# Forward pass of attention and gated-recurrence layers with feed-forward blocks

A Trainium2 kernel in raw Bass, and a series of changes to it. Each change is traced through the code, then its result is given.

The kernel streams weights in units through four slots: the sync queue loads `raw`, ACT writes the rounded high part to `wh`, DVE writes the remainder to `wl`, and PE forms each product from three matmuls. `landed`, `wh_ready` and `w_ready` carry each unit through those steps, and the freed counts passed to `high` keep a slot from being rewritten before PE has read it. In the recurrent layer, blocks 0 to 3 alternate between two halves of `gr`, `gi`, `gw` and `gm`: ACT computes the sigmoids, exponentials, tangents and roots, Pool and DVE the elementwise products, and DVE the scans. Sums and gated outputs gather in `ys`, which is split into high and low parts for the output projection. All order between engines comes from hand-placed semaphore counts.

## The inputs

The reference program's inputs, by name, type and shape:

~~~text
x: float32 [1, 256, 1024]
meta_tokens: float32 [16, 1024]
norm_gains: float32 [2, 6, 1024]
ffn_w_in: float32 [2, 2, 1024, 5632]
ffn_w_out: float32 [2, 2, 2816, 1024]
attn_w_qkv: float32 [1, 1024, 1536]
attn_q_gain: float32 [1, 64]
attn_k_gain: float32 [1, 64]
attn_w_o: float32 [1, 1024, 1024]
rec_w_in: float32 [1, 1024, 2048]
rec_conv_w: float32 [1, 4, 1024]
rec_conv_b: float32 [1, 1024]
rec_gate_w: float32 [1, 2, 2, 4, 256, 256]
rec_gate_b: float32 [1, 2, 2, 1024]
rec_lambda: float32 [1, 2, 1024]
rec_w_out: float32 [1, 1024, 1024]
~~~

## The kernel

This version passes the check below. Parts that the changes do not touch are left out, as marked.

~~~python
from contextlib import ExitStack
import numpy as np
import concourse.bass as bass
from concourse import mybir
ALU = mybir.AluOpType
ACT = mybir.ActivationFunctionType
F32 = mybir.dt.float32
F32R = mybir.dt.float32r
AX_X = mybir.AxisListType.X
P = 128
D = 1024
KC = D // P
SEQ = 256
META = 16
L = SEQ + META
FF = 2816
FC = FF // P
HD = 64
NKV = 4
GROUP = 4
QT_N = D // P
KT_N = NKV * HD // P
QKT = KT_N + QT_N
CONVW = 4
CONVL = 2
NB = 4
GRID_W = 64
THETA = 10000.0
EPS = 1e-6
WEIGHT_SLOTS = 4
UNIT_TILES = 16
OUT_K = (6, 6, 5, 5)
TOK = [(0, P), (P, P), (2 * P, L - 2 * P)]
KT = 96
KTOK = [0, KT, L - KT]
OVERLAP = 2 * KT - KTOK[2]
FFN_IN_UNITS = FC
FFN_OUT_UNITS = 4 * len(OUT_K)
FFN_UNITS = FFN_IN_UNITS + FFN_OUT_UNITS
U_QKV = FFN_UNITS
U_WO = U_QKV + 6
U_FFN = [0, U_WO + 4, U_WO + 4 + FFN_UNITS, 0]
U_REC = U_FFN[2] + FFN_UNITS
REC_ORDER = ["x0", "x1", "e0", "g0", "g1", "x2", "x3", "e1", "g2", "g3", "e2", "e3"]
U_ROUT = U_REC + len(REC_ORDER)
U_FFN[3] = U_ROUT + 4
UNITS = U_FFN[3] + FFN_UNITS
GAIN = lambda layer, i, c: (layer * 6 + i) * KC + c
V_CONVW, V_CONVB, V_GATEB, V_LAM, V_QG, V_KG = 0, 32, 40, 72, 88, 89
VB = 90
C_ID, C_ONES, C_BONES, C_ROT, C_COS, C_SIN = 0, P, P + 1, P + 3, 2 * P + 3, 2 * P + 3 + L
C_N = 2 * P + 3 + 2 * L
NPROJ = 6
TILES_S = 9
# ... lines 55 to 77 left out
def build(nc, x, meta, gains, ffn_in, ffn_out, w_qkv, q_gain, k_gain, w_o, rec_in, conv_w, conv_b,
          gate_w, gate_b, lam, rec_out, consts, out):
    ctx = ExitStack()
    with ctx:
        def sb(name, shape, dt=F32):
            return ctx.enter_context(nc.sbuf_tensor(name, shape, dt))
        def sem(name):
            return ctx.enter_context(nc.semaphore(name))
        h = sb("h", [P, KC, L])
        xh, xl = sb("xh", [P, KC, L], F32R), sb("xl", [P, KC, L], F32R)
        raw = sb("raw", [P, WEIGHT_SLOTS, UNIT_TILES * P])
        wh = sb("wh", [P, WEIGHT_SLOTS, UNIT_TILES * P], F32R)
        wl = sb("wl", [P, WEIGHT_SLOTS, UNIT_TILES * P], F32R)
        mg = sb("mg", [P, KC, L])
# ... lines 92 to 115 left out
        with nc.sbuf_tensor("ah", [P, FC, L], F32R) as ah, nc.sbuf_tensor("al", [P, FC, L], F32R) as al:
            pass
        with nc.sbuf_tensor("tok_in", [P, 3, D], F32) as tok_in, nc.sbuf_tensor("vrow", [96, 2, P], F32) as vrow, \
                nc.sbuf_tensor("tok_out", [P, 2, D], F32) as tok_out:
            pass
        with nc.sbuf_tensor("qt", [P, QT_N, L], F32) as qt, nc.sbuf_tensor("kd", [P, NKV, L], F32) as kd, \
                nc.sbuf_tensor("vt", [KT, 3, NKV * HD], F32) as vt, nc.sbuf_tensor("pt", [KT, 2, 3, GROUP, L], F32) as pt:
            pass
        with nc.sbuf_tensor("xch", [P, 2, 2, L], F32R) as xch, nc.sbuf_tensor("xcl", [P, 2, 2, L], F32R) as xcl, \
                nc.sbuf_tensor("xc", [P, 2, 2, L], F32) as xc, nc.sbuf_tensor("gr", [P, 2, 2, 2, L], F32) as gr, \
                nc.sbuf_tensor("gi", [P, 2, 2, 2, L], F32) as gi, nc.sbuf_tensor("gw", [P, 2, 2, 2, L], F32) as gw, \
                nc.sbuf_tensor("gm", [P, 2, 2, 2, L], F32) as gm:
            pass
        ctx.enter_context(nc.sbuf_tensor("region", [P, 2 * FC * L], F32))
        bank = [ctx.enter_context(nc.psum_tensor(f"bank{i}", [P, 512], F32)) for i in range(8)]
        SUM_POST, SUM_PRE = bank[6], bank[7]
        SC = 384
        QSUM, ROTB, QSCALE = bank[5], bank[6], bank[7]
        S_BANK = (bank[0], bank[1], bank[6], bank[7])
# ... lines 135 to 142 left out
        ys = tmp
        s_in, s_vec = sem("gains_landed"), sem("vectors_landed")
        table_loaded, warm_set = sem("table_loaded"), sem("warm_set")
        s_rope = sem("rotary_tables_landed")
        s_xin = sem("tokens_landed")
        landed = [sem(f"landed{i}") for i in range(WEIGHT_SLOTS)]
        wh_ready, w_ready, out_unit_used = sem("wh_ready"), sem("w_ready"), sem("out_unit_used")
        vecs_t, x_trans = sem("vecs_transposed"), sem("x_transposed")
        lam_a, lam_v = sem("lambda_act"), sem("lambda_dve")
        h_ready, xh_ready, x_ready = sem("h_ready"), sem("xh_ready"), sem("x_ready")
        hsq_ready, hacc_step, pre_sum, pre_root, rc_ready, r_spread, r_ready = (sem(n) for n in (
            "hsq_ready", "hacc_step", "pre_sum", "pre_root", "rc_ready", "r_spread", "r_ready"))
        gu_done, gate_scaled, silu_done, up_scaled, a_full, ah_ready, a_ready = (sem(n) for n in (
            "gu_done", "gate_scaled", "silu_done", "up_scaled", "a_full", "ah_ready", "a_ready"))
        proj_done, sq_ready, mg_ready, acc_step, post_sum, post_root, rt_ready, rt_spread, mg_scaled = (sem(n) for n in (
            "proj_done", "sq_ready", "mg_ready", "acc_step", "post_sum", "post_root", "rt_ready", "rt_spread", "mg_scaled"))
        qk_done, q_squared, q_gained, q_sum, q_step, q_root, q_rot, q_cos, q_sin, q_roped, q_spread, q_final = (sem(n) for n in (
            "qk_done", "q_squared", "q_gained", "q_sum", "q_step", "q_root", "q_rot", "q_cos", "q_sin", "q_roped", "q_spread", "q_final"))
        v_done, rsq_ready, v_ready, k_dup = (sem(n) for n in ("v_done", "rsq_ready", "v_ready", "k_dup"))
        s_done, nmax_ready, p_exp, p_inv, p_norm, t_done, pt_even, pt_odd, pv_done, oh_ready, o_ready = (sem(n) for n in (
            "s_done", "nmax_ready", "p_exp", "p_inv", "p_norm", "t_done", "pt_even", "pt_odd", "pv_done", "oh_ready", "o_ready"))
        xr_done, pad_zero, xr_scaled, conv_step, xch_ready, xcl_ready = (sem(n) for n in (
            "xr_done", "pad_zero", "xr_scaled", "conv_step", "xch_ready", "xcl_ready"))
        g_done, sig_done, exp_done, tanh_done, rec_step, root_done, ix_done, b_done, scan_done, ysum_done = (sem(n) for n in (
            "g_done", "sig_done", "exp_done", "tanh_done", "rec_step", "root_done", "ix_done", "b_done", "scan_done", "ysum_done"))
        e_done, e_scaled, gelu_done, y_full, yh_ready, y_ready = (sem(n) for n in (
            "e_done", "e_scaled", "gelu_done", "y_full", "yh_ready", "y_ready"))
        out_t, s_out = sem("out_transposed"), sem("out_stored")
        out_copied = [sem("out_copied0"), sem("out_copied1")]
        vec_ready = sem("vec_ready")
        landed_at, count = [], [0] * WEIGHT_SLOTS
        for u in range(UNITS):
            gates = U_REC <= u < U_ROUT and REC_ORDER[u - U_REC][0] == "g"
            count[u % WEIGHT_SLOTS] += 64 if gates else 16
            landed_at.append(count[u % WEIGHT_SLOTS])
        def slot(u):
            return u % WEIGHT_SLOTS
        def y_part(high, c):
            if c < 4:
                return (xch if high else xcl)[:, c // 2, c % 2, :]
            return (xh if high else xl)[:, c, :]
        FFN_OF_PROJ = {0: 0, 2: 1, 3: 2, 5: 3}
        X_OF_FFN = (0, 2, 3, 5)
        PRE_GAIN = [(0, 0), (0, 2), (0, 4), (1, 0), (1, 2), (1, 4)]
        POST_GAIN = [(0, 1), (0, 3), (0, 5), (1, 1), (1, 3), (1, 5)]
        PROJ_BANKS = {n: ((4, 5), (0, 1), (0, 1), (2, 3)) if n in FFN_OF_PROJ else ((0, 1), (2, 3), (4, 5), (0, 1)) for n in range(NPROJ)}
        PROJ_T0 = [META if n >= 4 else 0 for n in range(NPROJ)]
        FFN_T0 = [0, 0, 0, META]
        ACC = 8
        def turned_tile(a):
            j, t = divmod(a, TILES_S)
            src = bank[2 + a % 2][0:KT, 0:3 * P]
# ... lines 195 to 198 left out
        def ffn_banks(m):
            return {0: (0, 1), 1: (2, 3), 2: (4, 5)}.get(m, (2, 3) if m % 2 == 0 else (0, 1))
        REC_BANKS = {"x0": bank[0:2], "x1": bank[2:4], "e0": bank[4:6], "x2": bank[2:4], "x3": bank[4:6],
                     "e1": bank[2:4], "e2": bank[4:6], "e3": bank[2:4]}
        GATE_BANKS = (bank[0], bank[1], bank[6], bank[7])
        block = ctx.enter_context(nc.Block())
        @block.sync
        def _(sp):
            def load(u, it, kn, src):
                if u >= WEIGHT_SLOTS:
                    sp.wait_ge(w_ready, u - WEIGHT_SLOTS + 1 + WEIGHT_SLOTS * it)
                dst = raw[:, slot(u), 0:kn * 256].rearrange("p (k c) -> p k c", k=kn)
                sp.dma_start(dst, src).then_inc(landed[slot(u)], 16)
            def ffn(n):
                u0 = U_FFN[n]
                vin = ffn_in[n // 2, n % 2].rearrange("(k p) c -> p k c", p=P)
                vout = ffn_out[n // 2, n % 2].rearrange("(k p) c -> p k c", p=P)
                def pair(u, it, col):
                    load(u, it, KC, vin[:, :, bass.ds(col, 256)])
                    load(u + 1, it, KC, vin[:, :, bass.ds(col + FF, 256)])
# ... lines 219 to 253 left out
            for j, what in enumerate(REC_ORDER):
                n, u = int(what[1]), U_REC + j
                if what[0] == "g":
                    sp.wait_ge(w_ready, u - WEIGHT_SLOTS + 1)
                    dst = raw[:, slot(u), :].rearrange("p (g k c) -> p g k c", g=4, k=2)
                    for g in range(4):
                        sp.dma_start(dst[:, g], gate_w[g // 2, g % 2, n].rearrange("(k p) c -> p k c", p=P)).then_inc(landed[slot(u)], 16)
                else:
                    c0 = (D if what[0] == "x" else 0) + 256 * n
                    load(u, 0, KC, v[:, :, c0:c0 + 256])
            v = rec_out.rearrange("(k p) c -> p k c", p=P)
            for j in range(4):
                load(U_ROUT + j, 0, KC, v[:, :, 256 * j:256 * j + 256])
            ffn(3)
            for t in range(2):
# ... lines 269 to 272 left out
        def _(pe):
            def product(dst, u, tile, mh, ml, first, last):
                a = wh[:, slot(u), tile * P:(tile + 1) * P]
                b = wl[:, slot(u), tile * P:(tile + 1) * P]
                pe.matmul(dst, b, mh, start=first, stop=False)
                pe.matmul(dst, a, ml, start=False, stop=False)
                return pe.matmul(dst, a, mh, start=False, stop=last)
# ... lines 280 to 286 left out
            def mean_of_h(n):
                pe.wait_ge(hacc_step, 8 * n + 8)
                for c, a in enumerate(KTOK):
                    last = pe.matmul(SUM_PRE[0:KT, SC + c:SC + c + 1], hacc[:, a:a + KT], mean_w, start=True, stop=True)
                last.then_inc(pre_sum, 1)
            def spread_r(n):
                pe.wait_ge(rc_ready, n + 1)
                spread(SUM_PRE, rc_pre).then_inc(r_spread, 1)
# ... lines 295 to 322 left out
                def pair(p, it):
                    for j in range(2):
                        m = 2 * p + j
                        before = {2: None, 3: f0, 4: f0 + 1}.get(m, f0 + m - 2)
                        mtile(u0 + 2 * p, it, j, ffn_banks(m), f0 + m, before)
# ... lines 328 to 409 left out
                def rotate(t):
                    pe.wait_ge(q_gained, t + 1)
                    if t:
                        pe.wait_ge(q_sin, t)
                    pe.matmul(ROTB[:, 0:L], rotm, qp[:, t % 2, :], start=True, stop=True).then_inc(q_rot, 1)
                def spread_scale(t):
                    pe.wait_ge(q_step, 3 * t + 3)
                    if t:
                        pe.wait_ge(q_final, t)
                    spread(QSCALE, hs[:, t].rearrange("p c g -> p (c g)"), 2).then_inc(q_spread, 1)
# ... lines 420 to 457 left out
                def turned(a):
                    pe.wait_ge(pt_odd if a % 2 else pt_even, a // 2 + 1)
# ... lines 460 to 494 left out
            def recurrent():
# ... lines 496 to 507 left out
                for j, what in enumerate(REC_ORDER[2:], 2):
                    n, u = int(what[1]), U_REC + j
                    pe.wait_ge(w_ready, u + 1)
                    if what[0] == "g":
                        pe.wait_ge(xcl_ready, 2 * n + 2)
                        for o in range(8 * n, 8 * n + 8):
# ... lines 514 to 516 left out
                            for k in range(2):
                                last = product(GATE_BANKS[o % 4][:, 0:L], u, (g * 2 + k) * 2 + m,
                                               xch[:, n % 2, k, :], xcl[:, n % 2, k, :], k == 0, k == 1)
                            last.then_inc(g_done, 1)
                    else:
                        x_part = what[0] == "x"
# ... lines 523 to 559 left out
        def _(act):
            def high(u, it, kn=KC, freed=None):
                act.wait_ge(landed[slot(u)], landed_at[u] + 16 * it)
                if freed is not None:
                    act.wait_ge(*freed)
                act.activation(wh[:, slot(u), 0:kn * 256], raw[:, slot(u), 0:kn * 256], ACT.Copy).then_inc(wh_ready, 1)
            def x_high(n, c):
                t0 = PROJ_T0[n - 1] if n else 0
                g = GAIN(*PRE_GAIN[n], c)
                act.wait_ge(h_ready, 8 * n + c + 1)
                act.activation(xh[:, c, t0:L], h[:, c, t0:L], ACT.Copy, scale=vec_a[:, g:g + 1]).then_inc(xh_ready, 1)
            def h_square(n, c):
                t0 = PROJ_T0[n - 1] if n else 0
                if 8 * n + c >= 2:
                    act.wait_ge(hacc_step, 8 * n + c - 1)
                act.activation(sqh[:, c % 2, t0:L], h[:, c, t0:L], ACT.Square).then_inc(hsq_ready, 1)
            def make_x(n):
                for c in range(KC):
                    x_high(n, c)
                    h_square(n, c)
            def root_of_h(n):
                act.wait_ge(pre_sum, n + 1)
                act.activation(rc_pre[:, :], SUM_PRE[0:KT, SC:SC + 3], ACT.Sqrt, bias=EPS).then_inc(pre_root, 1)
# ... lines 583 to 594 left out
            def root_of_projection(pj):
                act.wait_ge(post_sum, pj + 1)
                act.activation(rc_post[:, :], SUM_POST[0:KT, SC:SC + 3], ACT.Sqrt, bias=EPS).then_inc(post_root, 1)
            loads = [0]
            def load_table(func):
                if loads[0]:
                    act.wait_ge(table_loaded, loads[0])
                loads[0] += 1
                act.activation(warm[:, 1:2], warm[:, 0:1], func).then_inc(table_loaded, 1)
            def lambda_exponents():
                act.wait_ge(vec_ready, 3)
                act.activation(small[:, 0, :], vec_b[:, V_LAM:V_QG], ACT.Abs).then_inc(lam_a, 1)
                act.wait_ge(lam_a, 1)
                act.activation(small[:, 1, :], small[:, 0, :], ACT.Exp, scale=-1.0).then_inc(lam_a, 1)
            def ffn(n, after):
                u0, f0, t0, pj = U_FFN[n], n * FC, FFN_T0[n], X_OF_FFN[n]
                def silu(m, it=0):
                    b = m % 2
                    act.wait_ge(gate_scaled, f0 + m + 1 + 4 * it)
                    if f0 + m >= 2:
                        act.wait_ge(a_full, f0 + m - 1 + 4 * it)
                    act.activation(sl[:, b, t0:L], gp[:, b, t0:L], ACT.Silu).then_inc(silu_done, 1)
                def hidden_high(m, it=0):
                    b = m % 2
                    act.wait_ge(a_full, f0 + m + 1 + 4 * it)
                    act.activation(ah[:, m, t0:L] if isinstance(it, int) else
                                   ah[:, bass.ds(4 * it + m, 1), t0:L].rearrange("p a l -> p (a l)"),
                                   aa[:, b, t0:L], ACT.Copy).then_inc(ah_ready, 1)
# ... lines 623 to 652 left out
                def next_unit(g, j, it, freed):
                    if g < 3:
                        high(u0 + FFN_IN_UNITS + 4 * g + j + 4, it, OUT_K[j], freed)
                    elif after is not None:
                        high(u0 + FFN_UNITS + j, 0, KC, freed)
# ... lines 658 to 683 left out
                def root(t):
                    act.wait_ge(q_step, 3 * t + 1)
                    v = hs[:, t].rearrange("p c g -> p (c g)")
                    act.activation(v, v, ACT.Sqrt, bias=EPS).then_inc(q_root, 1)
# ... lines 688 to 701 left out
                def exponent(a):
                    act.wait_ge(nmax_ready, a + 1)
                    if a >= 4:
                        act.wait_ge(t_done, a - 3)
                    act.activation(prow[:, a % 4, :], S_BANK[a % 4][:, 0:L], ACT.Exp, bias=nmax[:, a:a + 1],
                                   accum_out=rsum[:, a:a + 1]).then_inc(p_exp, 1)
                def place(a):
                    act.wait_ge(t_done, a + 1)
                    if a % TILES_S < 2 and a >= 2 * TILES_S:
                        act.wait_ge(pv_done, 2 * (a // TILES_S) - 2)
                    dst, src = turned_tile(a)
                    act.activation(dst, src, ACT.Copy).then_inc(pt_even, 1)
                def out_high(pair):
                    act.wait_ge(pv_done, pair + 1)
                    act.activation(xh[:, pair, :], bank[4 + pair % 2][:, 0:L], ACT.Copy).then_inc(oh_ready, 1)
# ... lines 717 to 729 left out
            def recurrent():
                def split_next(what):
                    n = int(what[1])
                    used = {"x": (xr_done, 2 * n + 2), "g": (g_done, 8 * n + 8), "e": (e_done, 2 * n + 2)}[what[0]]
                    high(U_REC + REC_ORDER.index(what) + WEIGHT_SLOTS, 0, KC, used)
                def conv_high(n):
                    for i in range(2):
                        m = 2 * n + i
                        act.wait_ge(conv_step, 2 * CONVW * n + 2 * CONVW - 1 + i)
                        if n >= 2:
                            act.wait_ge(g_done, 8 * n - 8)
                        act.activation(xch[:, n % 2, i, :], xc[:, n % 2, i, :], ACT.Copy).then_inc(xch_ready, 1)
                def gates(n, d):
                    for o in range(8 * n + 4 * d, 8 * n + 4 * d + 4):
                        g, i = o % 8 // 2, o % 2
                        act.wait_ge(g_done, o + 1)
                        if n >= 2 and o % 8 == 0:
                            act.wait_ge(scan_done, 4 * n - 4)
                        dst = (gr, gi)[g % 2][:, n % 2, d, i, :]
                        v = V_GATEB + g * KC + 2 * n + i
                        act.activation(dst, GATE_BANKS[o % 4][:, 0:L], ACT.Sigmoid, bias=vec_b[:, v:v + 1]).then_inc(sig_done, 1)
                def exponents(n, d):
                    act.wait_ge(sig_done, 8 * n + 4 * d + 4)
                    for i in range(2):
                        act.activation(gw[:, n % 2, d, i, :], gr[:, n % 2, d, i, :], ACT.Exp,
                                       scale=c8[:, d, 2 * n + i:2 * n + i + 1]).then_inc(exp_done, 1)
                def tangents(n, d):
                    act.wait_ge(exp_done, 4 * n + 2 * d + 2)
                    for i in range(2):
                        act.activation(gr[:, n % 2, d, i, :], gr[:, n % 2, d, i, :], ACT.Tanh,
                                       scale=c4[:, d, 2 * n + i:2 * n + i + 1]).then_inc(tanh_done, 1)
                def input_scale(n, d):
                    act.wait_ge(rec_step, 6 * n + 3 * d + 2)
                    act.activation(gw[:, n % 2, d], gw[:, n % 2, d], ACT.Sqrt, scale=-1.0).then_inc(root_done, 1)
                def gelu(n):
                    act.wait_ge(e_scaled, 2 * n + 2)
                    v = mg[:, 2 * n:2 * n + 2, PROJ_T0[4]:L]
                    act.activation(v, v, ACT.Gelu_apprx_tanh).then_inc(gelu_done, 1)
                def y_high(n):
                    act.wait_ge(y_full, n + 1)
                    s, t = slice(2 * n, 2 * n + 2), slice(PROJ_T0[4], L)
                    act.activation((xch[:, n, :, t] if n < 2 else xh[:, s, t]), ys[:, s, t], ACT.Copy).then_inc(yh_ready, 1)
# ... lines 772 to 774 left out
                conv_high(0)
                split_next("x0")
                conv_high(1)
                gates(0, 0)
                split_next("x1")
                gates(0, 1)
                split_next("e0")
                split_next("g0")
                gates(1, 0)
                gates(1, 1)
                split_next("g1")
                for n in range(2):
                    for d in range(2):
                        exponents(n, d)
                        tangents(n, d)
                conv_high(2)
                split_next("x2")
                load_table(ACT.Sqrt)
                input_scale(0, 0)
                input_scale(0, 1)
                input_scale(1, 0)
                input_scale(1, 1)
                load_table(ACT.Sigmoid)
                gates(2, 0)
                conv_high(3)
                gates(2, 1)
                split_next("x3")
                gates(3, 0)
                split_next("e1")
                gates(3, 1)
                for n in (2, 3):
                    for d in range(2):
                        exponents(n, d)
                split_next("g2")
                gelu(0)
                gelu(1)
                for n in (2, 3):
                    for d in range(2):
                        tangents(n, d)
                gelu(2)
                gelu(3)
                load_table(ACT.Sqrt)
                for n in (2, 3):
                    for d in range(2):
                        input_scale(n, d)
                y_high(0)
                y_high(1)
                act.wait_ge(e_done, KC)
                y_high(2)
                y_high(3)
                split_next("g3")
                split_next("e2")
                split_next("e3")
            act.dma_start(cst[:, 0:C_ROT], consts[:, 0:C_ROT]).then_inc(s_in, 16)
            act.dma_start(tok_in[0:META, 0, :], meta).then_inc(s_xin, 16)
            act.dma_start(tok_in[0:L - 2 * P, 2, :], x[2 * P - META:SEQ, :]).then_inc(s_xin, 16)
            act.wait_ge(vec_ready, 2)
            act.wait_ge(warm_set, 1)
            for c in range(KC):
                x_high(0, c)
            high(0, 0)
            high(1, 0)
            for c in range(KC):
                h_square(0, c)
            high(2, 0)
            high(3, 0)
            ffn(0, True)
            make_x(1)
            high(U_FFN[0] + FFN_UNITS + 3, 0)
            attention()
            projection(1, U_WO)
            make_x(2)
# ... lines 847 to 852 left out
            recurrent()
            projection(4, U_ROUT)
            make_x(5)
            high(U_ROUT + 3 + 4, 0)
            ffn(3, None)
            for i in range(2):
# ... lines 859 to 861 left out
        def _(dve):
            def low(u, it, kn=KC):
                dve.wait_ge(wh_ready, u + 1 + WEIGHT_SLOTS * it)
                w = raw[:, slot(u), 0:kn * 256]
                dve.tensor_tensor(wl[:, slot(u), 0:kn * 256], w, wh[:, slot(u), 0:kn * 256].bitcast(F32), ALU.subtract).then_inc(w_ready, 1)
            def low_x(n, c):
                t0 = PROJ_T0[n - 1] if n else 0
                g = GAIN(*PRE_GAIN[n], c)
                dve.wait_ge(xh_ready, 8 * n + c + 1)
                dve.scalar_tensor_tensor(xl[:, c, t0:L], h[:, c, t0:L], vec_a[:, g:g + 1], xh[:, c, t0:L].bitcast(F32),
                                         ALU.mult, ALU.subtract).then_inc(x_ready, 1)
            def rc_of_h(n):
                dve.wait_ge(pre_root, n + 1)
                dve.reciprocal(rc_pre[:, :], rc_pre[:, :]).then_inc(rc_ready, 1)
            def r_of_h(n):
                rc_of_h(n)
                dve.wait_ge(r_spread, n + 1)
                dve.tensor_copy(r[:, :], SUM_PRE[:, 0:L]).then_inc(r_ready, 1)
                dve.wait_ge(r_ready, n + 1 if n == 0 else n)
            def add_squares(pj, m, it=0):
                t0 = PROJ_T0[pj]
                dve.wait_ge(sq_ready, 8 * pj + m + 1 + 2 * it)
                dve.wait_ge(acc_step, ACC * pj + m + 2 + 2 * it)
                dve.tensor_tensor(acc[:, t0:L], acc[:, t0:L], sqb[:, m % 2, t0:L], ALU.add).then_inc(acc_step, 1)
# ... lines 886 to 900 left out
            def ffn(n, after):
# ... lines 902 to 930 left out
                def pair(p, it=0):
# ... lines 932 to 935 left out
                    for j in range(2):
                        out_unit = 2 * p + j + 4 - FFN_IN_UNITS
                        low(u0 + 2 * p + j + 4, it, OUT_K[out_unit] if out_unit >= 0 else KC)
                scaled(0)
                scaled(1)
                low(u0 + 4, 0)
                hidden(0)
                hidden(1)
                tile_low(0)
                tile_low(1)
                low(u0 + 5, 0)
                pair(1)
                with dve.Fori(0, 3) as it:
# ... lines 949 to 953 left out
                def next_unit(g, j, it):
                    if g < 3:
                        low(u0 + FFN_IN_UNITS + 4 * g + j + 4, it, OUT_K[j])
                    elif after is not None:
                        low(u0 + FFN_UNITS + j, 0)
# ... lines 959 to 973 left out
            def projection(pj, u0):
                for g in range(4):
                    if g < 3:
                        add_squares(pj, 2 * g)
                        add_squares(pj, 2 * g + 1)
                        low(u0 + g + 4, 0)
                residual(pj)
            def attention():
                def head_root_in(t):
                    dve.wait_ge(q_sum, t + 1)
                    dve.tensor_tensor(hs[:, t], QSUM[0:KT, 0:6].rearrange("p (c g) -> p c g", g=2),
                                      rsq[:, :].rearrange("p (c o) -> p c o", o=1).broadcast_to([KT, 3, 2]), ALU.mult).then_inc(q_step, 1)
# ... lines 986 to 991 left out
                def times_sin(t):
                    dve.wait_ge(q_rot, t + 1)
                    if t >= 2:
                        dve.wait_ge(q_roped, t - 1)
                    dve.tensor_tensor(pad[:, t % 2, 0:L], ROTB[:, 0:L], sin, ALU.mult).then_inc(q_sin, 1)
# ... lines 997 to 1012 left out
                dve.wait_ge(rsq_ready, 1)
                low(U_QKV + 4, 0)
                low(U_QKV + 5, 0)
                head_root_in(0)
                times_sin(0)
                for t in range(KT_N, QKT):
# ... lines 1019 to 1022 left out
                    if t % 2:
                        low(U_QKV + 2 + (t - KT_N) // 2 + 4, 0)
                head_factor(QKT - 2)
                head_root_in(QKT - 1)
# ... lines 1027 to 1030 left out
                def maximum(a):
                    dve.wait_ge(s_done, a + 1)
                    dve.tensor_reduce(nmax[:, a:a + 1], S_BANK[a % 4][:, 0:L], AX_X, ALU.max, negate=True).then_inc(nmax_ready, 1)
                def normalise(a):
                    dve.wait_ge(p_exp, a + 1)
                    dve.reciprocal(rinv[:, a:a + 1], rsum[:, a:a + 1]).then_inc(p_inv, 1)
                    dve.wait_ge(p_inv, a + 1)
                    dve.tensor_scalar(prow[:, a % 4, :], prow[:, a % 4, :], rinv[:, a:a + 1], None, ALU.mult).then_inc(p_norm, 1)
                def place(a):
                    dve.wait_ge(t_done, a + 1)
                    if a % TILES_S < 2 and a >= 2 * TILES_S:
                        dve.wait_ge(pv_done, 2 * (a // TILES_S) - 2)
                    dst, src = turned_tile(a)
                    dve.tensor_copy(dst, src).then_inc(pt_odd, 1)
                def out_low(pair):
                    dve.wait_ge(oh_ready, pair + 1)
                    dve.tensor_tensor(xl[:, pair, :], bank[4 + pair % 2][:, 0:L], xh[:, pair, :].bitcast(F32), ALU.subtract).then_inc(o_ready, 1)
# ... lines 1048 to 1061 left out
            def recurrent():
                def x_scaled(n):
                    for i in range(2):
# ... lines 1065 to 1068 left out
                        dve.tensor_tensor(pad[:, i, CONVL:CONVL + L], REC_BANKS["x%d" % n][i][:, 0:L], r[:, :], ALU.mult).then_inc(xr_scaled, 1)
                def e_part(n):
                    for i in range(2):
                        m, t = 2 * n + i, slice(PROJ_T0[4], L)
                        dve.wait_ge(e_done, m + 1)
                        dve.tensor_tensor(mg[:, m, t], REC_BANKS["e%d" % n][i][:, t], r[:, t], ALU.mult).then_inc(e_scaled, 1)
                def split_next(what):
                    low(U_REC + REC_ORDER.index(what) + WEIGHT_SLOTS, 0)
                def conv(n):
                    dve.wait_ge(xr_scaled, 2 * n + 2)
                    if n >= 2:
                        dve.wait_ge(ix_done, 2 * n - 2)
                    for tap in range(CONVW):
                        for i in range(2):
                            m = 2 * n + i
                            v = V_CONVW + tap * KC + m
                            if tap == 0:
                                dve.tensor_scalar(xc[:, n % 2, i, :], pad[:, i, 0:L], vec_b[:, v:v + 1],
                                                  vec_b[:, V_CONVB + m:V_CONVB + m + 1], ALU.mult, ALU.add).then_inc(conv_step, 1)
                            else:
                                dve.wait_ge(conv_step, 2 * (CONVW * n + tap) + i - 1)
                                dve.scalar_tensor_tensor(xc[:, n % 2, i, :], pad[:, i, tap:tap + L], vec_b[:, v:v + 1], xc[:, n % 2, i, :],
                                                         ALU.mult, ALU.add).then_inc(conv_step, 1)
                flat = "p m l -> p (m l)"
                def decay(n, d):
                    fr, fw, fm = (v[:, n % 2, d].rearrange(flat) for v in (gr, gw, gm))
                    dve.wait_ge(tanh_done, 4 * n + 2 * d + 2)
                    if n >= 2:
                        dve.wait_ge(ysum_done, n - 1)
                    dve.scalar_tensor_tensor(fm, fw, 1.0, fr, ALU.add, ALU.mult).then_inc(rec_step, 1)
                    dve.wait_ge(rec_step, 6 * n + 3 * d + 1)
                    dve.scalar_tensor_tensor(fw, fm, 2.0, fm, ALU.subtract, ALU.mult).then_inc(rec_step, 1)
                    dve.tensor_scalar(fr, fm, -1.0, 1.0, ALU.mult, ALU.add).then_inc(rec_step, 1)
                def scans(n, d):
                    dve.wait_ge(b_done, 2 * n + d + 1)
                    for i in range(2):
                        a_, b_, o_ = (v[:, n % 2, d, i, :] for v in (gr, gi, gm))
                        if d:
                            a_, b_, o_ = a_[:, ::-1], b_[:, ::-1], o_[:, ::-1]
                        dve.tensor_tensor_scan(o_, a_, b_, 0.0, ALU.mult, ALU.add).then_inc(scan_done, 1)
                def y_low(n):
                    dve.wait_ge(yh_ready, n + 1)
                    s, t = slice(2 * n, 2 * n + 2), slice(PROJ_T0[4], L)
                    y_h, y_l = (xch[:, n, :, t], xcl[:, n, :, t]) if n < 2 else (xh[:, s, t], xl[:, s, t])
                    dve.tensor_tensor(y_l, ys[:, s, t], y_h.bitcast(F32), ALU.subtract).then_inc(y_ready, 1)
                r_of_h(4)
                x_scaled(0)
                conv(0)
                low(U_REC + 3, 0)
                x_scaled(1)
                conv(1)
                split_next("x0")
                e_part(0)
                split_next("x1")
                split_next("e0")
                split_next("g0")
                split_next("g1")
                x_scaled(2)
                conv(2)
                decay(0, 0)
                decay(0, 1)
                decay(1, 0)
                decay(1, 1)
                split_next("x2")
                scans(0, 0)
                scans(0, 1)
                x_scaled(3)
                conv(3)
                scans(1, 0)
                scans(1, 1)
                e_part(1)
                split_next("x3")
                split_next("e1")
                split_next("g2")
                e_part(2)
                decay(2, 0)
                decay(2, 1)
                e_part(3)
                decay(3, 0)
                decay(3, 1)
                last = NB - 1
                for d in range(2):
                    dve.wait_ge(root_done, 2 * last + d + 1)
                    dve.wait_ge(ix_done, 2 * last + d + 1)
                    dve.wait_ge(b_done, 2 * last)
                    fi, fw = gi[:, last % 2, d].rearrange(flat), gw[:, last % 2, d].rearrange(flat)
                    dve.tensor_tensor(fi, fi, fw, ALU.mult).then_inc(b_done, 1)
                for n in (2, 3):
                    for d in range(2):
                        scans(n, d)
                dve.wait_ge(scan_done, 4 * NB)
                dve.wait_ge(ysum_done, last)
                s, t = slice(2 * last, 2 * last + 2), slice(PROJ_T0[4], L)
                dve.tensor_tensor(ys[:, s, :], gm[:, last % 2, 0], gm[:, last % 2, 1], ALU.add).then_inc(ysum_done, 1)
                y_low(0)
                y_low(1)
                dve.wait_ge(ysum_done, NB)
                dve.wait_ge(gelu_done, NB)
                dve.wait_ge(y_full, last)
                dve.tensor_tensor(ys[:, s, t], ys[:, s, t], mg[:, s, t], ALU.mult).then_inc(y_full, 1)
                y_low(2)
                y_low(3)
                split_next("g3")
                split_next("e2")
                split_next("e3")
            def softplus():
                steps = [0]
                def link(ins):
                    steps[0] += 1
                    ins.then_inc(lam_v, 1)
                    dve.wait_ge(lam_v, steps[0])
                e, w, z, zz, p, m0 = (small[:, i, :] for i in (1, 2, 3, 4, 5, 6))
                dve.wait_ge(lam_a, 2)
                link(dve.tensor_scalar(w, e, 2.0, None, ALU.add))
                link(dve.reciprocal(w, w))
                link(dve.tensor_tensor(z, e, w, ALU.mult))
                link(dve.tensor_tensor(zz, z, z, ALU.mult))
# ... lines 1186 to 1208 left out
            for u in range(WEIGHT_SLOTS):
                low(u, 0)
            ffn(0, True)
            low(U_FFN[0] + FFN_UNITS + 3, 0)
            attention()
            projection(1, U_WO)
            low(U_WO + 3 + 4, 0)
            ffn(1, True)
            low(U_FFN[1] + FFN_UNITS + 3, 0)
            ffn(2, True)
            dve.memset(pad[:, :, 0:CONVL], 0.0).then_inc(pad_zero, 1)
            dve.memset(pad[:, :, CONVL + L:], 0.0).then_inc(pad_zero, 1)
            recurrent()
            projection(4, U_ROUT)
            low(U_ROUT + 3 + 4, 0)
            ffn(3, None)
            for i in range(2):
# ... lines 1226 to 1228 left out
        def _(pool):
            def sum_squares(n):
                t0 = PROJ_T0[n - 1] if n else 0
                if n:
                    pool.wait_ge(pre_sum, n)
                for c in range(KC):
                    pool.wait_ge(hsq_ready, 8 * n + c + 1)
                    if c == 0:
                        pool.tensor_copy(hacc[:, t0:L], sqh[:, 0, t0:L]).then_inc(hacc_step, 1)
                    else:
                        pool.wait_ge(hacc_step, 8 * n + c)
                        pool.tensor_tensor(hacc[:, t0:L], hacc[:, t0:L], sqh[:, c % 2, t0:L], ALU.add).then_inc(hacc_step, 1)
            def rotary():
                def times_cos(t):
                    pool.wait_ge(q_gained, t + 1)
                    if t >= 2:
                        pool.wait_ge(q_roped, t - 1)
                    pool.tensor_tensor(qc[:, t % 2, :], qp[:, t % 2, :], cos, ALU.mult).then_inc(q_cos, 1)
                def roped(t):
                    pool.wait_ge(q_sin, t + 1)
                    pool.wait_ge(q_cos, t + 1)
                    if t >= 2:
                        pool.wait_ge(q_final, t - 1)
                    pool.tensor_tensor(qn[:, t % 2, :], qc[:, t % 2, :], pad[:, t % 2, 0:L], ALU.add).then_inc(q_roped, 1)
                pool.wait_ge(s_rope, 16)
                times_cos(0)
                for t in range(1, QKT):
                    times_cos(t)
                    roped(t - 1)
                    if t == KT_N + 1:
                        pool.wait_ge(q_final, KT_N)
                        pool.dma_start(kd[HD:P, 0:NKV:2, :], kd[0:HD, 0:NKV:2, :]).then_inc(k_dup, 16)
                        pool.dma_start(kd[0:HD, 1:NKV:2, :], kd[HD:P, 1:NKV:2, :]).then_inc(k_dup, 16)
                roped(QKT - 1)
            def recurrent():
                def conv_low(n):
                    for i in range(2):
                        pool.wait_ge(xch_ready, 2 * n + i + 1)
                        pool.tensor_tensor(xcl[:, n % 2, i, :], xc[:, n % 2, i, :], xch[:, n % 2, i, :].bitcast(F32),
                                           ALU.subtract).then_inc(xcl_ready, 1)
                def gated_input(n):
                    for d in range(2):
                        pool.wait_ge(sig_done, 8 * n + 4 * d + 4)
                        pool.tensor_tensor(gi[:, n % 2, d], gi[:, n % 2, d], xc[:, n % 2], ALU.mult).then_inc(ix_done, 1)
                def scan_input(n):
                    for d in range(2):
                        pool.wait_ge(root_done, 2 * n + d + 1)
                        pool.wait_ge(ix_done, 2 * n + d + 1)
                        pool.tensor_tensor(gi[:, n % 2, d], gi[:, n % 2, d], gw[:, n % 2, d], ALU.mult).then_inc(b_done, 1)
                def y_sum(n):
                    pool.wait_ge(scan_done, 4 * n + 4)
                    pool.tensor_tensor(ys[:, 2 * n:2 * n + 2, :], gm[:, n % 2, 0], gm[:, n % 2, 1], ALU.add).then_inc(ysum_done, 1)
                def y_gated(n):
                    pool.wait_ge(gelu_done, n + 1)
                    pool.wait_ge(ysum_done, n + 1)
                    s, t = slice(2 * n, 2 * n + 2), slice(PROJ_T0[4], L)
                    pool.tensor_tensor(ys[:, s, t], ys[:, s, t], mg[:, s, t], ALU.mult).then_inc(y_full, 1)
                conv_low(0)
                conv_low(1)
                gated_input(0)
                gated_input(1)
                conv_low(2)
                scan_input(0)
                scan_input(1)
                conv_low(3)
                y_sum(0)
                y_sum(1)
                gated_input(2)
                gated_input(3)
                y_gated(0)
                y_gated(1)
                scan_input(2)
                y_sum(2)
                y_gated(2)
            sum_squares(0)
            sum_squares(1)
            rotary()
            sum_squares(2)
            sum_squares(3)
            sum_squares(4)
            recurrent()
            sum_squares(5)
_INS = ["x", "meta_tokens", "norm_gains", "ffn_w_in", "ffn_w_out", "attn_w_qkv", "attn_q_gain", "attn_k_gain",
        "attn_w_o", "rec_w_in", "rec_conv_w", "rec_conv_b", "rec_gate_w", "rec_gate_b", "rec_lambda", "rec_w_out"]
_LAYERED = _INS[5:]
_OUT = (1, SEQ, D)
def kernel(**inputs):
    import concourse.bacc as _bacc
    from concourse.bass_utils import run_bass_kernel_spmd as _run
    nc = _bacc.Bacc("TRN2", target_bir_lowering=False, num_devices=1)
    arrays, args = {}, []
    for name in _INS:
        a = np.ascontiguousarray(inputs[name])
        arrays[f"in_{name}"] = a
        ap = nc.dram_tensor(f"in_{name}", a.shape, mybir.dt.from_np(a.dtype), kind="ExternalInput").ap()
        args.append(ap[0] if name == "x" or name in _LAYERED else ap)
    arrays["in_consts"] = shape_constants()
    args.append(nc.dram_tensor("in_consts", (P, C_N), F32, kind="ExternalInput").ap())
    out = nc.dram_tensor("out_0", _OUT, F32, kind="ExternalOutput").ap()
# ... lines 1328 to 1331 left out
~~~

## The check

Each version is built for the chip and then run in the instruction-level simulator with its race detector on. The run must end, and the outputs must be finite and agree with the reference within bounds. A version can fail by a data race (a PSUM bank conflict among them), a semaphore race, a deadlock, NaN or inf, wrong values, a read of memory that it has not written, or a refusal by the build. The simulator fills memory that was never written with NaN and refuses most reads of bytes that still belong to an earlier tile.

## Change 1, to the kernel above

~~~diff
--- before.py
+++ after.py
@@ -170,6 +170,7 @@
         out_t, s_out = sem("out_transposed"), sem("out_stored")
         out_copied = [sem("out_copied0"), sem("out_copied1")]
         vec_ready = sem("vec_ready")
+        last_b_done = sem("last_b_done")
         landed_at, count = [], [0] * WEIGHT_SLOTS
         for u in range(UNITS):
             gates = U_REC <= u < U_ROUT and REC_ORDER[u - U_REC][0] == "g"
@@ -805,7 +806,6 @@
                 for n in (2, 3):
                     for d in range(2):
                         exponents(n, d)
-                split_next("g2")
                 gelu(0)
                 gelu(1)
                 for n in (2, 3):
@@ -822,6 +822,7 @@
                 act.wait_ge(e_done, KC)
                 y_high(2)
                 y_high(3)
+                act.wait_ge(wh_ready, U_ROUT + 1)
                 split_next("g3")
                 split_next("e2")
                 split_next("e3")
@@ -1100,7 +1101,8 @@
                     dve.scalar_tensor_tensor(fw, fm, 2.0, fm, ALU.subtract, ALU.mult).then_inc(rec_step, 1)
                     dve.tensor_scalar(fr, fm, -1.0, 1.0, ALU.mult, ALU.add).then_inc(rec_step, 1)
                 def scans(n, d):
-                    dve.wait_ge(b_done, 2 * n + d + 1)
+                    if (n, d) != (NB - 1, 1):
+                        dve.wait_ge(b_done, 2 * n + d + 1)
                     for i in range(2):
                         a_, b_, o_ = (v[:, n % 2, d, i, :] for v in (gr, gi, gm))
                         if d:
@@ -1139,29 +1141,32 @@
                 e_part(1)
                 split_next("x3")
                 split_next("e1")
-                split_next("g2")
+                dve.wait_ge(wh_ready, U_ROUT)
+                dve.wait_ge(landed[slot(U_ROUT)], landed_at[U_ROUT])
+                dve.wait_ge(g_done, 8 * 2 + 8)
+                dve.tensor_copy(wh[:, slot(U_ROUT), :], raw[:, slot(U_ROUT), :]).then_inc(wh_ready, 1)
+                low(U_ROUT, 0)
                 e_part(2)
                 decay(2, 0)
+                e_part(3)
                 decay(2, 1)
-                e_part(3)
                 decay(3, 0)
                 decay(3, 1)
+                for n, d in ((2, 0), (2, 1), (3, 0)):
+                    dve.wait_ge(root_done, 2 * n + d + 1)
+                    dve.wait_ge(ix_done, 2 * n + d + 1)
+                    fi, fw = gi[:, n % 2, d].rearrange(flat), gw[:, n % 2, d].rearrange(flat)
+                    dve.tensor_tensor(fi, fi, fw, ALU.mult).then_inc(b_done, 1)
+                    scans(n, d)
+                y_low(0)
+                y_low(1)
+                dve.wait_ge(last_b_done, 1)
+                scans(3, 1)
                 last = NB - 1
-                for d in range(2):
-                    dve.wait_ge(root_done, 2 * last + d + 1)
-                    dve.wait_ge(ix_done, 2 * last + d + 1)
-                    dve.wait_ge(b_done, 2 * last)
-                    fi, fw = gi[:, last % 2, d].rearrange(flat), gw[:, last % 2, d].rearrange(flat)
-                    dve.tensor_tensor(fi, fi, fw, ALU.mult).then_inc(b_done, 1)
-                for n in (2, 3):
-                    for d in range(2):
-                        scans(n, d)
                 dve.wait_ge(scan_done, 4 * NB)
                 dve.wait_ge(ysum_done, last)
                 s, t = slice(2 * last, 2 * last + 2), slice(PROJ_T0[4], L)
                 dve.tensor_tensor(ys[:, s, :], gm[:, last % 2, 0], gm[:, last % 2, 1], ALU.add).then_inc(ysum_done, 1)
-                y_low(0)
-                y_low(1)
                 dve.wait_ge(ysum_done, NB)
                 dve.wait_ge(gelu_done, NB)
                 dve.wait_ge(y_full, last)
@@ -1297,7 +1302,9 @@
                 gated_input(3)
                 y_gated(0)
                 y_gated(1)
-                scan_input(2)
+                pool.wait_ge(root_done, 2 * NB)
+                pool.wait_ge(ix_done, 2 * NB)
+                pool.tensor_tensor(gi[:, 1, 1], gi[:, 1, 1], gw[:, 1, 1], ALU.mult).then_inc(last_b_done, 1)
                 y_sum(2)
                 y_gated(2)
             sum_squares(0)
~~~

The change moves the high split of unit `U_ROUT` from ACT to DVE, moves and reorders the last `gi`-by-`gw` products, scans and `y_low` calls, and adds `last_b_done`. Two things are to be checked: whether `wh_ready` counts each unit once, in order, across both engines, and whether each `scans` call reads `gi` only after its product under the new `b_done` and `last_b_done` counts.

`U_REC` is 124 and `REC_ORDER.index("g2")` is 8, so with `WEIGHT_SLOTS` added the moved unit is 136, `U_ROUT`. ACT's `split_next("e1")` splits unit 135 and brings `wh_ready` to 136; from there to `split_next("g3")` ACT issues no `high`. DVE waits for 136, for the landed weights and for `g_done` 24, PE's last use of unit 132 in that slot, and its `tensor_copy` makes 137. `low(U_ROUT, 0)` waits for 137, and so does ACT before splitting unit 137. Each unit counts once, in order.

Pool's `scan_input(0)` and `scan_input(1)` bring `b_done` to 4, which DVE waited for in `scans(1, 1)`. The DVE loop adds 5, 6 and 7, each after `root_done` and `ix_done` reach `2 * n + d + 1`, and its three `scans` calls wait for 5, 6 and 7. For (3, 1) Pool multiplies once both counts are 8 and raises `last_b_done`, which DVE awaits. The `y_low` calls ahead wait for ACT's `y_high(0)` and `y_high(1)`. Those wait for `y_gated(0)` and `y_gated(1)`, issued before Pool's product, and stand behind `input_scale` calls whose `rec_step` counts come from decays that DVE issued earlier, so no circle forms.

Verdict: it passes the check.

Result: the version passed the check.

## Change 2, on top of change 1

~~~diff
--- before.py
+++ after.py
@@ -822,7 +822,6 @@
                 act.wait_ge(e_done, KC)
                 y_high(2)
                 y_high(3)
-                act.wait_ge(wh_ready, U_ROUT + 1)
                 split_next("g3")
                 split_next("e2")
                 split_next("e3")
~~~

The change removes ACT's wait for `wh_ready` to reach `U_ROUT + 1` before `split_next("g3")`. Two things are to be checked: whether the remaining waits, such as `y_full` in `y_high(3)`, place DVE's `tensor_copy` increment of `wh_ready` before ACT's next one, and whether each later `low` passes its `wh_ready` wait only once its own unit of `wh` is written.

Up to `split_next("e1")`, unit 135, ACT's splits bring `wh_ready` to 136. On DVE the `tensor_copy` for unit 136 is followed by `low(U_ROUT, 0)`, whose wait for 137 holds DVE until that copy has counted. Later in the same DVE stream comes a product that raises `y_full`. Pool raises `y_full` three times, in `y_gated(0)` to `y_gated(2)`, and DVE waits for `last`, which is 3, before its own, so count 4 is DVE's. `y_high(3)` waits for `y_full` 4, and ACT issues `split_next("g3")` after it. The copy's increment therefore precedes ACT's next one.

ACT then splits units 137, 138 and 139 with one increment each, giving 138, 139 and 140. The Trainium skill, "PSUM — Partial Sum Buffer", states that the ScalarE queue is strict FIFO, so those counts arrive in unit order. `low` waits for `u + 1`: 137 comes from DVE's own copy, and 138, 139 and 140 from the splits of the three units read. Each `low` passes only when its unit of `wh` is written.

Verdict: it passes the check.

Result: the version passed the check.

## Change 3, on top of change 1

~~~diff
--- before.py
+++ after.py
@@ -1303,7 +1303,6 @@
                 y_gated(0)
                 y_gated(1)
                 pool.wait_ge(root_done, 2 * NB)
-                pool.wait_ge(ix_done, 2 * NB)
                 pool.tensor_tensor(gi[:, 1, 1], gi[:, 1, 1], gw[:, 1, 1], ALU.mult).then_inc(last_b_done, 1)
                 y_sum(2)
                 y_gated(2)
~~~

The change removes Pool's wait on `ix_done` before its product of `gi[:, 1, 1]` and `gw[:, 1, 1]`, keeping the wait on `root_done`. Two things are to be checked: whether `gated_input(3)` is known to have finished writing `gi[:, 1, 1]` when the product reads it, and whether the `root_done` wait covers every other write the product depends on.

`gated_input(3)` runs on Pool; its pass with `d` equal to 1 writes `gi[:, 1, 1]` and raises `ix_done` to 8. Pool then issues `y_gated(0)`, `y_gated(1)` and the product that reads `gi[:, 1, 1]`. The waits in between are `gelu_done` 1 and 2, `ysum_done` 1 and 2, and `root_done` 8. `ysum_done` 2 comes from `y_sum(1)`, issued before `gated_input(2)`; `root_done` 8 follows `rec_step` 23 from `decay(3, 1)`, which rests on no `ix_done` 8.

The Trainium skill, "GPSIMD Engine Reference", says that completion gates whatever waits on the semaphore and does not hold back the next Pool instruction. So nothing shows the write of `gi` finished before the read: a data race. The stale read that page measures concerns another core's partitions, while here each core rereads its own sixteen; what breaks is the completion order the race detector requires.

The `gw[:, 1, 1]` operand is safe, since `input_scale(3, 1)` writes it and makes `root_done` 8.

Verdict: it fails with a data race.

Result: the version failed with a data race.

~~~text
RaceCondition: Single-core race (core 0)
READ(gi) without proper synchronization with prior op WRITE(gi) which is Pool instruction #89, but this READ is only synchronized with Pool instructions through #85.
Prior Instruction I-11673 :  PL TensorTensor wait:S[sig_done]>=32 out=[dt.float32@gi_set+1632:[[2176, 128], [1, 544]]] in=[dt.float32@gi_set+1632:[[2176, 128], [1, 544]], dt.float32@xc_set+544:[[1088, 128], [1, 544]]] op=AluOpType.mult  update:S[ix_done]++1
Current Instruction I-11681 :  PL TensorTensor wait:S[root_done]>=8 out=[dt.float32@gi_set+1632:[[2176, 128], [1, 544]]] in=[dt.float32@gi_set+1632:[[2176, 128], [1, 544]], dt.float32@gw_set+1632:[[2176, 128], [1, 544]]] op=AluOpType.mult  update:S[last_b_done]++1
~~~
